# A change to a kernel

A Trainium2 kernel in raw Bass for eight cores. Each change is traced through the code before it is run; then its result is given, and at the end why.

## The inputs

From the reference program:

~~~python
D_MODEL = 1024
BATCH = 8
SEQ = 2048
DEPTH = 2
N_A_LAYERS = DEPTH // 2
N_B_LAYERS = DEPTH - N_A_LAYERS
HEAD_DIM = 64
RWKV_HEADS = D_MODEL // HEAD_DIM
DECAY_LORA = 64
AAA_LORA = 64
GATE_LORA = 160
ATTN_HEADS = D_MODEL // HEAD_DIM
KV_HEADS = 4
GROUP = ATTN_HEADS // KV_HEADS
WINDOW = 128
BLOCK = 128
D_FF = 2816
CONV_WIDTH = 3
RMS_EPS = 1e-6
GN_EPS = 64e-5
NEG_INF = -1e30
def setup_inputs(seed: int = 0) -> dict:
    key = jax.random.key(seed)
    ks = jax.random.split(key, 27)
    nrm = lambda k, shape, scale: jax.random.normal(k, shape, jnp.float32) * scale
    D, NA, NB = D_MODEL, N_A_LAYERS, N_B_LAYERS
    return {
        'x': nrm(ks[0], (BATCH, SEQ, D), 1.0),
        'norm_g': 1.0 + nrm(ks[1], (DEPTH, 4, D), 0.05),
        'mu': jax.random.uniform(ks[2], (NA, 6, D), jnp.float32),
        'w_rkv': nrm(ks[3], (NA, 3, D, D), D ** -0.5),
        'w_decay0': jax.random.uniform(ks[4], (NA, D), jnp.float32, -6.5, -1.5),
        'w_decay1': nrm(ks[5], (NA, D, DECAY_LORA), D ** -0.5),
        'w_decay2': nrm(ks[6], (NA, DECAY_LORA, D), 0.1 * DECAY_LORA ** -0.5),
        'a0': nrm(ks[7], (NA, D), 0.1),
        'a1': nrm(ks[8], (NA, D, AAA_LORA), D ** -0.5),
        'a2': nrm(ks[9], (NA, AAA_LORA, D), 0.5 * AAA_LORA ** -0.5),
        'g1': nrm(ks[10], (NA, D, GATE_LORA), D ** -0.5),
        'g2': nrm(ks[11], (NA, GATE_LORA, D), GATE_LORA ** -0.5),
        'k_k': 0.85 + nrm(ks[12], (NA, D), 0.05),
        'k_a': 1.0 + nrm(ks[13], (NA, D), 0.05),
        'r_k': nrm(ks[14], (NA, RWKV_HEADS, HEAD_DIM), 0.1),
        'gn_g': 1.0 + nrm(ks[15], (NA, D), 0.05),
        'gn_b': nrm(ks[16], (NA, D), 0.01),
        'w_o_rwkv': nrm(ks[17], (NA, D, D), D ** -0.5),
        'kv_g': 1.0 + nrm(ks[18], (D,), 0.05),
        'w_kv': nrm(ks[19], (D, 2 * KV_HEADS * HEAD_DIM), D ** -0.5),
        'w_q': nrm(ks[20], (NB, D, ATTN_HEADS * HEAD_DIM), D ** -0.5),
        'sinks': nrm(ks[21], (NB, ATTN_HEADS), 0.5),
        'w_o_attn': nrm(ks[22], (NB, ATTN_HEADS * HEAD_DIM, D), (ATTN_HEADS * HEAD_DIM) ** -0.5),
        'w_up': nrm(ks[23], (DEPTH, D, 2 * D_FF), D ** -0.5),
        'conv_w': nrm(ks[24], (DEPTH, CONV_WIDTH, 2 * D_FF), CONV_WIDTH ** -0.5),
        'conv_b': nrm(ks[25], (DEPTH, 2 * D_FF), 0.01),
        'w_down': nrm(ks[26], (DEPTH, D_FF, D), D_FF ** -0.5),
    }
~~~

## The kernel

This version passes the check below. Parts that the changes do not touch are left out, as marked.

~~~python
import numpy as np
import concourse.bass as bass
import concourse.mybir as mybir
from contextlib import ExitStack
from concourse.bass_utils import run_bass_kernel_spmd
F32 = mybir.dt.float32
BF16 = mybir.dt.bfloat16
AF = mybir.ActivationFunctionType
ALU = mybir.AluOpType
AX = mybir.AxisListType
T, D, DFF = 2048, 1024, 2816
NCST = 1352
# ... lines 13 to 19 left out
class Waits:
# ... lines 21 to 23 left out
    def wait_ge(self, sem, val):
        if self.done.get(id(sem), 0) < val:
            self.done[id(sem)] = val
            self.e.wait_ge(sem, val)
class KB:
    def __init__(self, nc, es, dram):
        self.nc, self.es, self.d = nc, es, dram
        self.arena = es.enter_context(nc.sbuf_tensor("arena", [128, ASZ // 4], F32))
        self.cst = es.enter_context(nc.sbuf_tensor("cst_sb", [128, NCST], F32))
# ... lines 33 to 41 left out
        self.ident = self.cst[:, 0:128]
# ... lines 43 to 45 left out
        self.blkf = self.cst[:, 512:640]
        self.eps_rms = self.cst[:, 1344:1345]
        self.eps_gn = self.cst[:, 1345:1346]
    def sem(self, name):
        if name not in self.sems:
            self.sems[name] = self.es.enter_context(self.nc.semaphore(name))
        return self.sems[name]
# ... lines 53 to 67 left out
    def bank(self, b, lo=0, hi=512):
        return self.pp[b // 2][:, (b % 2) * 512 + lo: (b % 2) * 512 + hi]
# ... lines 70 to 76 left out
    def run(self, pe=None, act=None, dve=None, pool=None, sp=None):
        with self.nc.Block() as block:
            if pe is not None:
                @block.tensor
                def _(e):
                    self.wpe.e = e
                    pe(e, self.wpe)
            if act is not None:
                @block.scalar
                def _(e):
                    self.wact.e = e
                    act(e, self.wact)
            if dve is not None:
                @block.vector
                def _(e):
                    self.wdve.e = e
                    dve(e, self.wdve)
            if pool is not None:
                @block.gpsimd
                def _(e):
                    self.wpool.e = e
                    pool(e, self.wpool)
            if sp is not None:
                @block.sync
                def _(e):
# ... lines 102 to 105 left out
def setup(k):
    d = k.d
    d_cst, v_set = k.sem("d_cst"), k.sem("v_set")
    def sp(e, w):
        e.dma_start(out=k.cst[:], in_=d["cst"][:, :]).then_inc(d_cst, 16)
        e.dma_start(out=k.par[:, 0:NPAR], in_=d["par"][:, :]).then_inc(d_cst, 16)
    def dve(e, w):
        w.wait_ge(d_cst, 32)
        e.tensor_copy(k.cstb[:], k.cst[:])
        e.tensor_scalar(k.par[:, NPAR:NPAR + 48], k.par[:, 64:112], -1.0, 1.0, ALU.mult, ALU.add)
        e.tensor_scalar(k.par[:, NPAR + 48:NPAR + 64], k.par[:, 112:128], 0.5, None, ALU.mult)
        e.tensor_scalar(k.par[:, NPAR + 64:NPAR + 72], k.par[:, 136:144], -2.0, 2.0, ALU.mult, ALU.add)
# ... lines 118 to 121 left out
def load_x(k, src, inst):
    k.wreset()
    xin = [k.walloc(D, F32) for _ in range(2)]
    d_xin = [k.sem("d_xin0"), k.sem("d_xin1")]
    p_lx, v_lx, a_lx = k.sem("p_lx"), k.sem("v_lx"), k.sem("a_lx")
# ... lines 127 to 133 left out
    def pe(e, w):
        for tt in range(16):
            n = base + tt
            w.wait_ge(d_xin[tt % 2], 16 * (n // 2 + 1))
            for half in range(2):
                w.wait_ge(v_lx if half == 0 else a_lx, n)
                for j in range(4):
                    c = half * 4 + j
                    ins = e.transpose(k.bank(6 + half, j * 128, (j + 1) * 128), xin[tt % 2][:, c * 128:(c + 1) * 128], k.ident)
# ... lines 143 to 149 left out
    def act(e, w):
        for tt in range(16):
            n = base + tt
            w.wait_ge(p_lx, 2 * n + 2)
            e.activation(k.xT[:, 4:8, tt * 128:(tt + 1) * 128],
                         k.bank(7).rearrange("p (c t) -> p c t", c=4), AF.Copy).then_inc(a_lx, 1)
    k.run(sp=sp, pe=pe, dve=dve, act=act)
def store_x(k, dst):
    k.wreset()
    xo = [k.walloc(D, F32) for _ in range(2)]
    d_xo = [k.sem("d_xo0"), k.sem("d_xo1")]
    p_sx, v_sx, a_sx = k.sem("p_sx"), k.sem("v_sx"), k.sem("a_sx")
    def pe(e, w):
        for tt in range(16):
            for half in range(2):
                w.wait_ge(v_sx if half == 0 else a_sx, tt)
                for j in range(4):
                    c = half * 4 + j
                    ins = e.transpose(k.bank(6 + half, j * 128, (j + 1) * 128), k.xT[:, c, tt * 128:(tt + 1) * 128], k.ident)
# ... lines 169 to 175 left out
    def act(e, w):
        for tt in range(16):
# ... lines 178 to 180 left out
            e.activation(xo[tt % 2][:, 512:1024], k.bank(7), AF.Copy).then_inc(a_sx, 1)
# ... lines 182 to 189 left out
def prenorm(k, gvec, tmp_off, inst):
# ... lines 191 to 194 left out
    a_sq, p_ss, a_rt, v_rs, v_h, g_h0 = (k.sem(n) for n in ("a_sq", "p_ss", "a_rt", "v_rs", "v_h", "g_h0"))
# ... lines 196 to 200 left out
    def act(e, w):
        for tg in range(4):
# ... lines 203 to 209 left out
            e.activation(t1, k.bank(7), AF.Sqrt, bias=k.eps_rms, scale=1.0 / D).then_inc(a_rt, 1)
    def pe(e, w):
        for tg in range(4):
# ... lines 213 to 218 left out
        for tg in range(4):
# ... lines 220 to 228 left out
class PostNorm:
    def __init__(self, k, off, gvec, inst):
# ... lines 231 to 236 left out
        self.p_pr, self.v_po, self.a_ps, self.p_ps, self.a_pt, self.v_pr, self.g_pm, self.v_px = (
            k.sem(n) for n in ("p_pr", "v_po", "a_ps", "p_ps", "a_pt", "v_pr", "g_pm", "v_px"))
# ... lines 239 to 251 left out
    def dve(self, e, w, tg):
# ... lines 253 to 258 left out
        for oc in range(8):
            w.wait_ge(self.g_pm, 8 * P + oc + 1)
            x = k.xT[:, oc, tg * 512:(tg + 1) * 512]
            e.scalar_tensor_tensor(x, self.o[:, oc, :], k.pcol(self.gvec, oc), x, ALU.mult, ALU.add).then_inc(self.v_px, 1)
        w.wait_ge(self.v_px, 8 * P + 8)
    def act(self, e, w, tg):
# ... lines 265 to 271 left out
        e.activation(self.t, k.bank(7), AF.Sqrt, bias=k.eps_rms, scale=1.0 / D).then_inc(self.a_pt, 1)
# ... lines 273 to 278 left out
def lora_weights(k, raw, la, lb, wd2a2, g2w, sel):
    d = k.d
    d_lw, g_lw = k.sem("d_lw"), k.sem("g_lw")
    def pool(e, w):
# ... lines 283 to 285 left out
        e.dma_start(out=wd2a2[0:64, :], in_=d["w_decay2"][:, :]).then_inc(d_lw, 16)
        e.dma_start(out=wd2a2[64:128, :], in_=d["a2"][:, :]).then_inc(d_lw, 16)
        e.dma_start(out=g2w[:, 0, :], in_=d["g2"][0:128, :]).then_inc(d_lw, 16)
        e.dma_start(out=g2w[0:32, 1, :], in_=d["g2"][128:160, :]).then_inc(d_lw, 16)
        e.dma_start(out=sel[0:8], in_=d["sel"][:, :].rearrange("r (b m) -> r b m", b=4)).then_inc(d_lw, 16)
# ... lines 291 to 299 left out
def rwkv(k):
    d, hT = k.d, k.hT
    k.zT = hT
    k.wreset(OFF_X)
    A = lambda n, dt: k.walloc(n, dt, OFF_H)
    la = A(8 * 288, BF16).rearrange("p (k f) -> p k f", k=8)
# ... lines 306 to 313 stand in the diff
    Tp = [A(512, BF16).rearrange("p (n s) -> p n s", n=8) for _ in range(2)]
    Sf = A(512, F32).rearrange("p (c i) -> p c i", c=8)
    Sb = [A(512, BF16).rearrange("p (c i) -> p c i", c=8) for _ in range(2)]
    St = A(128, F32).rearrange("p (c i) -> p c i", c=2)
    Wb = A(128, BF16).rearrange("p (c i) -> p c i", c=2)
    Ub = A(128, BF16).rearrange("p (c i) -> p c i", c=2)
    y = A(512, F32)
    ysq = A(512, BF16)
    d8 = A(8, F32)
    e8 = A(8, F32)
    rd8 = A(8, F32)
    rs8 = A(8, F32)
    rsT = A(128, F32)
# ... lines 327 to 333 stand in the diff
    mix = [A(8 * 512, BF16).rearrange("p (k t) -> p k t", k=8) for _ in range(3)]
    tok = [A(1536, BF16).rearrange("p (x n i) -> p x n i", x=3, n=8) for _ in range(5)]
    ab = [A(1024, BF16).rearrange("p (n t) -> p n t", n=8) for _ in range(4)]
    ak = [A(1024, BF16).rearrange("p (n t) -> p n t", n=8) for _ in range(4)]
    Tf = [A(512, BF16).rearrange("p (n t) -> p n t", n=8) for _ in range(4)]
    gq = A(6 * 512, BF16).rearrange("p (g t) -> p g t", g=6)
    Bz = A(6 * 512, F32).rearrange("p (g t) -> p g t", g=6)
    th = A(1024, F32)
    cum = A(512, F32)
    t3 = A(8 * 65, F32).rearrange("p (n t) -> p n t", n=8)
    t2 = A(512, F32)
    kksq = A(512, BF16)
# ... lines 346 to 351 stand in the diff
    scm = A(512, BF16)
    rdT = A(128, F32)
    raw = k.bf(OFF_Z, 8 * 288).rearrange("p (k f) -> p k f", k=8)
    lora_weights(k, raw, la, lb, wd2a2, g2w, sel)
    hs = [slice(0, 64), slice(64, 128)]
    CS = [slice(n * 64, (n + 1) * 64) for n in range(8)]
    abm = k.cstb[:, 128:256].unsqueeze(1).to_broadcast([128, 8, 128])
    akm = k.cstb[:, 256:384].unsqueeze(1).to_broadcast([128, 8, 128])
    mnm = k.cstb[:, 384:448].unsqueeze(1).to_broadcast([128, 8, 64])
    cen = k.cstb[:, 448:512]
    id64 = k.cstb[:, 1280:1344]
# ... lines 363 to 368 stand in the diff
    w0h, a0h, two_m, rkh, gng8 = (lambda c, v=v: dcol(v, c) for v in range(5))
    eight = lambda ap: ap.rearrange("p (n t) -> p n t", n=8)
    NU = 32
    SLOTS = range(-1, NU + 2)
# ... lines 373 to 380 stand in the diff
    p_vt, a_vt, p_bk, a_bk = (k.sem(n) for n in ("p_vt", "a_vt", "p_bk", "a_bk"))
    p_ab, v_ab, p_mn, v_mn, p_ak, v_ak, g_T0, p_X, a_X, p_T, v_T = (
        k.sem(n) for n in ("p_ab", "v_ab", "p_mn", "v_mn", "p_ak", "v_ak", "g_T0", "p_X", "a_X", "p_T", "v_T"))
    g_cm, g_S0, p_W, a_W, p_U, a_U, p_S, v_St, v_Sb, g_Sf, p_Y = (
        k.sem(n) for n in ("g_cm", "g_S0", "p_W", "a_W", "p_U", "a_U", "p_S", "v_St", "v_Sb", "g_Sf", "p_Y"))
    a_y, p_var, v_e8, g_rs, p_rT, a_rT, p_rs, v_t, g_z1, g_z = (k.sem(n) for n in ("a_y", "p_var", "v_e8", "g_rs", "p_rT", "a_rT", "p_rs", "v_t", "g_z1", "g_z"))
    def chain_done(group):
        return 8 * (group + 1)
    def pe(e, w):
        def proj(bk, i, v):
# ... lines 391 to 401 stand in the diff
                for kk in range(8):
                    e.matmul(out, la[:, kk, lo:hi], hT[:, kk, cur], start=kk == 0, stop=False)
                for kk in range(8):
                    ins = e.matmul(out, lb[:, kk, lo:hi], hT[:, kk, prev], start=False, stop=kk == 7)
                ins.then_inc(p_lo, 1)
        def logits(v):
            tg, c = v // 8, v % 8
            cf = slice(c * 128, (c + 1) * 128)
# ... lines 410 to 419 stand in the diff
            proj(7, 1, v).then_inc(p_k, 1)
        def receptance(v):
            w.wait_ge(a_th, v + 1)
            proj(6, 0, v).then_inc(p_r, 1)
        def key_norm(v):
            w.wait_ge(a_kk, 2 * v + 1)
            w.wait_ge(a_th, v + 1)
            for tb in range(4):
                ins = e.matmul(k.bank(5, 2 * tb, 2 * tb + 2), kksq[:, tb * 128:(tb + 1) * 128], hsel, start=True, stop=True)
            ins.then_inc(p_n8, 1)
        def key_turn(v):
            w.wait_ge(v_rd8, v + 1)
            e.transpose(k.bank(5, 128, 256)[0:8, :], rd8, k.ident).then_inc(p_dT, 1)
        def key_scale(v):
            w.wait_ge(a_dT, v + 1)
            for tb in range(4):
                ins = e.matmul(k.bank(5, tb * 128, (tb + 1) * 128), sel[0:8, tb, :], rdT[0:8, :], start=True, stop=True)
            ins.then_inc(p_d, 1)
        def value(v):
            w.wait_ge(v_bt, v + 1)
# ... lines 440 to 450 stand in the diff
            e.matmul(k.bank(6), k.blkb, rkr, start=True, stop=True).then_inc(p_bo, 1)
        def value_tokens(v):
            w.wait_ge(a_v, v + 1)
            for n in range(8):
                for h in range(2):
                    ins = e.matmul(k.bank(5)[hs[h], CS[n]], vfm[v % 2][hs[h], CS[n]], cen[hs[h], :], start=True, stop=True)
            ins.then_inc(p_vt, 1)
        def key_tokens(v):
            w.wait_ge(v_B, v + 1)
            w.wait_ge(v_bt, v + 1)
            w.wait_ge(g_kt, v + 1)
# ... lines 462 to 467 left out
        def matrices_b(u):
            b, r = bt[u % 2], ar[u % 5]
            w.wait_ge(v_bt, u + 1)
# ... lines 471 to 482 left out
        def matrices_k(u):
            w.wait_ge(g_kt, u + 1)
# ... lines 485 to 515 left out
        def step_w(s):
            q = s // 8
            if s % 8 == 0:
                w.wait_ge(v_ak, 2 * q + 2)
                w.wait_ge(a_vt, 2 * q + 2)
                w.wait_ge(a_bk, 2 * q + 2)
                w.wait_ge(v_T, 5 * (2 * q + 2))
                w.wait_ge(g_S0, 1)
            w.wait_ge(v_Sb, s)
            for j, u, n, c in units_of(s):
                for h in range(2):
                    out = BD[hs[h], j * 64:(j + 1) * 64]
                    e.matmul(out, ak[u % 4][hs[h], n, 0:64], tok[u % 5][hs[h], 0, n, :], start=True, stop=False)
                    ins = e.matmul(out, ar[u % 5][hs[h], n, 0, :], Sb[n % 2][hs[h], c, :], start=False, stop=True)
            ins.then_inc(p_W, 1)
        def step_u(s):
            w.wait_ge(a_W, s + 1)
            for j, u, n, c in units_of(s):
                for h in range(2):
                    ins = e.matmul(BD[hs[h], 128 + j * 64:128 + (j + 1) * 64], Tf[u % 4][hs[h], n, :], Wb[hs[h], j, :], start=True, stop=True)
            ins.then_inc(p_U, 1)
        def step_s(s):
            w.wait_ge(a_U, s + 1)
            for j, u, n, c in units_of(s):
                for h in range(2):
                    out = BD[hs[h], 256 + j * 64:256 + (j + 1) * 64]
# ... lines 542 to 548 stand in the diff
                    e.matmul(out, Sb[n % 2][hs[h], c, :], ar[u % 5][hs[h], n, 1, :], start=True, stop=False)
# ... lines 550 to 591 stand in the diff
            if a:
                gate(v)
                key_scale(v)
            if ch: step_w(s + 2)
            if b: level(u, 4)
            if ch: step_u(s + 2)
            if a: value(v)
            if b: level(u, 5)
            if ch: step_s(s + 2)
            if a: bonus(v)
            if ch: step_w(s + 3)
            if b: level(u, 6)
            if ch: step_u(s + 3)
            if a:
# ... lines 606 to 628 stand in the diff
            w.wait_ge(v_sc, v)
            w.wait_ge(v_m, v)
# ... lines 631 to 640 stand in the diff
            w.wait_ge(v_sc, v + 1)
            w.wait_ge(g_kt, v)
            w.wait_ge(g_kb, v)
            w.wait_ge(g_A, v)
            w.wait_ge(v_r, v)
            w.wait_ge(g_pc, v)
            e.activation(t3[:, :, 1:65], eight(cum), AF.Exp, scale=-0.5 * C0)
            e.activation(t2, cum, AF.Exp, bias=mln2, scale=0.5 * C0).then_inc(a_ex, 1)
        def key_turn(v):
            w.wait_ge(p_dT, v + 1)
# ... lines 651 to 657 stand in the diff
            w.wait_ge(v_bv, v - 1)
            e.activation(vfm[v % 2], k.bank(5), AF.Copy).then_inc(a_v, 1)
        def gate(v):
            g = v // 2
            w.wait_ge(p_g, v + 1)
            w.wait_ge(g_z, 2 * (g - 3) + 2)
            e.activation(gq[:, (g % 3) * 2 + v % 2, :], k.bank(7), AF.Identity, scale=gng8(v % 8)).then_inc(a_g, 1)
        def value_tokens(v):
            w.wait_ge(p_vt, v + 1)
            w.wait_ge(p_Y, chain_done((v - 5) // 2))
            e.activation(tok[v % 5][:, 0], eight(k.bank(5)), AF.Copy).then_inc(a_vt, 1)
        def key_tokens(v):
            w.wait_ge(p_bk, v + 1)
            e.activation(tok[v % 5][:, 1:3], k.bankb(7).rearrange("p (x n i) -> p x n i", x=2, n=8), AF.Copy).then_inc(a_bk, 1)
        def powers(u, s):
            w.wait_ge(p_X, 5 * u + s)
            if s < 5:
                e.activation(XX[s % 2].rearrange("p x n s -> p (x n s)"), AB[:, :], AF.Copy).then_inc(a_X, 1)
            else:
                e.activation(XX[s % 2][:, 1], eight(AB[:, 512:1024]), AF.Copy).then_inc(a_X, 1)
        def step_w(s):
            w.wait_ge(p_W, s + 1)
            e.activation(Wb.rearrange("p c i -> p (c i)"), BD[:, 0:128], AF.Copy, scale=-1.0).then_inc(a_W, 1)
        def step_u(s):
            w.wait_ge(p_U, s + 1)
            w.wait_ge(p_Y, s)
            e.activation(Ub.rearrange("p c i -> p (c i)"), BD[:, 128:256], AF.Copy).then_inc(a_U, 1)
        def output(m):
            w.wait_ge(p_Y, 4 * m + 4)
            w.wait_ge(p_var, m)
# ... lines 688 to 707 stand in the diff
            if b: powers(u, 3)
            if a:
                key_turn(v)
                gate(v)
            if ch: step_w(s + 2)
            if b: powers(u, 4)
            if ch: step_u(s + 2)
            if a: value(v)
            if b: powers(u, 5)
            if ch:
                step_w(s + 3)
                step_u(s + 3)
            if a:
# ... lines 721 to 737 stand in the diff
            for kk in range(8):
                if kk + 1 < 8:
                    w.wait_ge(v_mix, 8 * tg + kk)
                    delta(kk + 1)
                w.wait_ge(v_xx, 8 * tg + kk + 1)
                for i, mu in enumerate((0, 2, 3)):
# ... lines 744 to 751 stand in the diff
        def key(v):
            w.wait_ge(v_m, v + 1)
            w.wait_ge(p_k, v + 1)
            w.wait_ge(a_kk, 2 * v + 2)
            w.wait_ge(g_kt, v)
            w.wait_ge(v_rkr, v)
            e.tensor_tensor(k2, k.bank(7), rmb, ALU.mult).then_inc(v_k2, 1)
        def key_norm(v):
            w.wait_ge(p_n8, v + 1)
            w.wait_ge(v_rd8, v)
            e.tensor_scalar(d8, k.bank(5, 0, 8), 1e-24, None, ALU.max).then_inc(v_d8, 1)
            w.wait_ge(v_d8, v + 1)
            w.wait_ge(p_dT, v)
            e.reciprocal(rd8, d8).then_inc(v_rd8, 1)
        def key_scale(v):
            w.wait_ge(p_d, v + 1)
            w.wait_ge(g_kb, v + 1)
            w.wait_ge(p_bk, v - 1)
            e.tensor_tensor(bt[v % 2], k.bank(5), kkn, ALU.mult).then_inc(v_bt, 1)
        def receptance(v):
            w.wait_ge(p_r, v + 1)
            w.wait_ge(a_ex, v + 1)
            w.wait_ge(p_Y, chain_done((v - 5) // 2))
            e.tensor_tensor(ar[v % 5][:, :, 1, :], eight(k.bank(6)), t3[:, :, 1:65], ALU.mult).then_inc(v_r, 1)
            w.wait_ge(v_k2, v + 1)
            w.wait_ge(p_bo, v)
            e.scalar_tensor_tensor(rkr, k.bank(6), rkh(v % 8), k2, ALU.mult, ALU.mult).then_inc(v_rkr, 1)
        def bonus(v):
# ... lines 780 to 787 left out
            e.scalar_tensor_tensor(Bz[:, (g % 3) * 2 + v % 2, :], rmb, k.pcol(20, v % 8), k.bank(7), ALU.add, ALU.mult).then_inc(v_B, 1)
# ... lines 789 to 797 left out
        def factor(u, s):
# ... lines 799 to 805 left out
            e.tensor_tensor(out, eight(BC), Tp[s % 2], ALU.add).then_inc(v_T, 1)
        def step_s(s):
            q, n = s // 8, s % 8
            c = (2 * q) % 8
            w.wait_ge(p_S, s + 1)
            w.wait_ge(g_Sf, s)
            w.wait_ge(v_Sb, s)
            e.tensor_tensor(St, BD[:, 256:384].rearrange("p (c i) -> p c i", c=2), Sf[:, c:c + 2, :], ALU.add).then_inc(v_St, 1)
            w.wait_ge(v_St, s + 1)
            w.wait_ge(p_Y, s)
            w.wait_ge(g_pc, 2 * q + 2)
            e.tensor_tensor(Sb[(n + 1) % 2][:, c:c + 2, :], St, pcs[:, q % 3, :, n:n + 1].to_broadcast([128, 2, 64]), ALU.mult).then_inc(v_Sb, 1)
# ... lines 818 to 842 stand in the diff
            if a: receptance(v)
            if ch: step_s(s + 1)
            if a: key_scale(v)
            if b:
                factor(u, 4)
                factor(u, 5)
            if ch: step_s(s + 2)
# ... lines 850 to 855 stand in the diff
        def weights(v):
            w.wait_ge(p_v, v - 1)
            e.dma_start(out=wr[v % 2].rearrange("p i k f -> p (i k f)"), in_=d["w_rkv"][v % 8, :, :]).then_inc(d_wr[v % 2], 16)
        def one(u):
# ... lines 860 to 868 stand in the diff
            w.wait_ge(g_Sf, 8 * (g - 3) + 8)
            w.wait_ge(v_Sb, 8 * (g - 3) + 8)
            e.tensor_copy(pcs[:, g % 3, v % 2, :], t3[:, :, 64]).then_inc(g_pc, 1)
        def products(v):
            w.wait_ge(a_kk, 2 * v + 2)
# ... lines 874 to 880 stand in the diff
            w.wait_ge(p_bk, v - 1)
            w.wait_ge(p_ak, v - 1)
            e.tensor_tensor(kt[v % 2], k2, t2, ALU.mult).then_inc(g_kt, 1)
            w.wait_ge(g_kka, v + 1)
            e.tensor_tensor(kkn, kkn, t2, ALU.mult).then_inc(g_kb, 1)
        def variance(m):
            w.wait_ge(v_e8, m + 1)
            w.wait_ge(p_rT, m)
            e.tensor_tensor(rs8, e8, mhalf, ALU.pow).then_inc(g_rs, 1)
        def step_s(s):
            q, n = s // 8, s % 8
            c = (2 * q) % 8
            w.wait_ge(v_St, s + 1)
            w.wait_ge(g_pc, 2 * q + 2)
            e.tensor_tensor(Sf[:, c:c + 2, :], St, pcs[:, q % 3, :, n:n + 1].to_broadcast([128, 2, 64]), ALU.mult).then_inc(g_Sf, 1)
        def output(m):
            q = m // 2
            c, g = (2 * q) % 8, (q % 3) * 2
            ts = slice((m % 2) * 256, (m % 2 + 1) * 256)
            tb = (q // 4) * 512 + (m % 2) * 256
            yv = y.rearrange("p (c t) -> p c t", c=2)
            w.wait_ge(v_t, m + 1)
            w.wait_ge(a_g, 2 * q + 2)
            e.tensor_tensor(yv, yv, gq[:, g:g + 2, ts], ALU.mult).then_inc(g_z1, 1)
            w.wait_ge(g_z1, m + 1)
            w.wait_ge(v_B, 2 * q + 2)
            w.wait_ge(v_mix, 8 * (q // 4) + 8)
            w.wait_ge(p_lo, 3 * (q // 4) + 3)
            e.tensor_tensor(k.zT[:, c:c + 2, tb:tb + 256], yv, Bz[:, g:g + 2, ts], ALU.add).then_inc(g_z, 1)
# ... lines 910 to 913 left out
        e.memset(Sf, 0.0)
        e.memset(Sb[0], 0.0).then_inc(g_S0, 1)
        w.wait_ge(g_S0, 1)
        weights(0)
        for u in SLOTS:
# ... lines 919 to 929 stand in the diff
            if ch:
                step_s(s + 1)
                step_s(s + 2)
                step_s(s + 3)
        variance(NU - 1)
        output(NU - 1)
        w.wait_ge(g_z, NU)
    k.run(pe=pe, act=act, dve=dve, pool=pool)
def rwkv_out(k, x_src):
# ... lines 939 to 942 left out
    d_wo = k.sem("d_wo")
    def pool(e, w):
        e.dma_start(out=wo, in_=rows(k.d["w_o_rwkv"][:, :])).then_inc(d_wo, 16)
        for tg in range(4):
# ... lines 947 to 949 left out
        for tg in range(4):
            pn.pe(e, w, wo, k.zT[:, :, tg * 512:(tg + 1) * 512], tg)
    def act(e, w):
        for tg in range(4):
            pn.act(e, w, tg)
    def dve(e, w):
        for tg in range(4):
            pn.dve(e, w, tg)
    k.run(pe=pe, act=act, dve=dve, pool=pool)
def ffn(k, l):
# ... lines 960 to 964 left out
    wdn = [k.walloc(22 * 128, BF16).rearrange("p (k f) -> p k f", k=22) for _ in range(2)]
    TOP = k.wtop
    cw = lambda kk, ch: k.par[:, 176 + (l * 3 + kk) * 44 + ch: 176 + (l * 3 + kk) * 44 + ch + 1]
    cb = lambda ch: k.par[:, 440 + l * 44 + ch: 440 + l * 44 + ch + 1]
# ... lines 969 to 973 left out
def ffn_up(k, l, hf, G, halo, wdn, cw, cb):
    d, hT = k.d, k.hT
    NW, PF = 8, 5
    wup = [k.walloc(8 * 128, BF16).rearrange("p (k f) -> p k f", k=8) for _ in range(NW)]
    cv = [k.walloc(1024, F32) for _ in range(4)]
    ga = [k.walloc(1024, F32) for _ in range(2)]
    d_wup = [k.sem("d_wup%d" % i) for i in range(NW)]
    d_wdn = [k.sem("d_wdn0"), k.sem("d_wdn1")]
    p_up, a_cv, v_c1, v_c2, v_c3, v_cv, a_ge, g_G = (
        k.sem(n) for n in ("p_up", "a_cv", "v_c1", "v_c2", "v_c3", "v_cv", "a_ge", "g_G"))
# ... lines 984 to 986 left out
    def pool(e, w):
        def load(n):
            N = inst * 44 + n
# ... lines 990 to 1004 left out
    def pe(e, w):
        for n in range(44):
            N = inst * 44 + n
# ... lines 1008 to 1016 left out
    def act(e, w):
        for n in range(44):
            N, i, ch = inst * 44 + n, n // 2, chan(n)
# ... lines 1020 to 1024 left out
            e.activation(cv[n % 4], banks(n), AF.Identity, bias=cb(ch), scale=cw(2, ch)).then_inc(a_cv, 1)
# ... lines 1026 to 1029 left out
    def dve(e, w):
        for n in range(44):
            N, ch, C, ps = inst * 44 + n, chan(n), cv[n % 4], banks(n)
            w.wait_ge(a_cv, N + 1)
            e.scalar_tensor_tensor(C[:, 1:1024], ps[:, 0:1023], cw(1, ch), C[:, 1:1024], ALU.mult, ALU.add).then_inc(v_c1, 1)
            w.wait_ge(v_c1, N + 1)
            ins = e.scalar_tensor_tensor(C[:, 2:1024], ps[:, 0:1022], cw(0, ch), C[:, 2:1024], ALU.mult, ALU.add)
            if hf == 0:
                e.tensor_copy(halo[:, ch, :], ps[:, 1022:1024]).then_inc(v_cv, 1)
            else:
# ... lines 1040 to 1042 left out
                e.scalar_tensor_tensor(C[:, 0:2], halo[:, ch, :], cw(0, ch), C[:, 0:2], ALU.mult, ALU.add).then_inc(v_c3, 1)
                w.wait_ge(v_c3, m + 1)
                e.scalar_tensor_tensor(C[:, 0:1], halo[:, ch, 1:2], cw(1, ch), C[:, 0:1], ALU.mult, ALU.add).then_inc(v_cv, 1)
        w.wait_ge(v_cv, inst * 44 + 44)
    k.run(pe=pe, act=act, dve=dve, pool=pool)
def ffn_down(k, l, hf, G, wdn):
    d = k.d
    o_sb = k.walloc(8 * 1024, F32).rearrange("p (c t) -> p c t", c=8)
    osq = [k.walloc(512, BF16) for _ in range(4)]
    pn_t = k.walloc(1024, F32)
    pn_r = k.walloc(1024, F32)
    d_wdn = [k.sem("d_wdn0"), k.sem("d_wdn1")]
    p_dn, v_do, a_dq, p_ds, a_dt, v_dr, g_dm, v_dx = (
        k.sem(n) for n in ("p_dn", "v_do", "a_dq", "p_ds", "a_dt", "v_dr", "g_dm", "v_dx"))
# ... lines 1057 to 1088 left out
    def act(e, w):
# ... lines 1090 to 1096 left out
        for g in range(2):
            w.wait_ge(p_ds, 2 * (base + 7) + g + 1)
            e.activation(pn_t[:, g * 512:(g + 1) * 512], k.bank(6 + g), AF.Sqrt, bias=k.eps_rms, scale=1.0 / D).then_inc(a_dt, 1)
    def dve(e, w):
# ... lines 1101 to 1104 left out
        for g in range(2):
# ... lines 1106 to 1109 left out
            for oc in range(8):
                x = k.xT[:, oc, tg * 512:(tg + 1) * 512]
                w.wait_ge(g_dm, 8 * f + oc + 1)
                e.scalar_tensor_tensor(x, o_sb[:, oc, gs], k.pcol(gvec, oc), x, ALU.mult, ALU.add).then_inc(v_dx, 1)
        w.wait_ge(v_dx, 8 * (2 * inst + 2))
    k.run(pe=pe, act=act, dve=dve, pool=pool)
def shared_kv(k):
# ... lines 1117 to 1123 left out
    d_wkv, g_wkd, p_kv, v_kv, a_kv = (k.sem(n) for n in ("d_wkv", "g_wkd", "p_kv", "v_kv", "a_kv"))
# ... lines 1125 to 1130 left out
    def pe(e, w):
        w.wait_ge(g_wkd, 1)
        for j in range(32):
            kvh, tg, tb = j // 4, j % 4, j - 16
# ... lines 1135 to 1139 left out
            for kk in range(8):
                if j < 16:
                    ins = e.matmul(k.bank(j % 4), wkd[:, kk, kvh, :], hT[:, kk, 1 + tg * 512: 1 + (tg + 1) * 512], start=kk == 0, stop=kk == 7)
                else:
                    ins = e.matmul(k.bank(4 + j % 4, 0, 256), hT[:, kk, 1 + tb * 128: 1 + (tb + 1) * 128], wkv[:, kk, 256:512],
# ... lines 1145 to 1154 left out
    def act(e, w):
        for j in range(1, 32, 2):
            w.wait_ge(p_kv, j + 1)
            if j < 16:
                e.activation(k.kT[:, j // 4, (j % 4) * 512:(j % 4 + 1) * 512], k.bank(j % 4), AF.Copy).then_inc(a_kv, 1)
            else:
                e.activation(k.vtok[:, j - 16, :], k.bank(4 + j % 4, 0, 256), AF.Copy).then_inc(a_kv, 1)
        w.wait_ge(a_kv, 16)
    k.run(pe=pe, act=act, dve=dve, pool=pool)
def queries(k, qT, wo, wq):
    d, hT = k.d, k.hT
    d_woa, d_wq, p_q, v_q, a_q = k.sem("d_woa"), [k.sem("d_wq0"), k.sem("d_wq1")], k.sem("p_q"), k.sem("v_q"), k.sem("a_q")
# ... lines 1167 to 1190 left out
    def act(e, w):
        for j in range(1, 32, 2):
            w.wait_ge(p_q, j + 1)
            e.activation(qT[:, j // 4, (j % 4) * 512:(j % 4 + 1) * 512], k.bank(j % 8), AF.Copy).then_inc(a_q, 1)
        w.wait_ge(a_q, 16)
    k.run(pe=pe, act=act, dve=dve, pool=pool)
def attn(k):
# ... lines 1198 to 1202 left out
    wq = [k.walloc(8 * 128, BF16).rearrange("p (k f) -> p k f", k=8) for _ in range(2)]
# ... lines 1204 to 1206 left out
    ssb = [k.walloc(260, F32) for _ in range(ND)]
    Pb = [k.walloc(260, BF16) for _ in range(ND)]
    PT = [k.walloc(256, BF16).rearrange("p (j q) -> p j q", j=2) for _ in range(ND)]
    sm = [k.walloc(8, F32) for _ in range(ND)]
    otok = [k.walloc(1024, BF16) for _ in range(2)]
    oT = k.walloc(8 * 512, BF16).rearrange("p (c t) -> p c t", c=8)
    pn = PostNorm(k, OFF_H, 5, 1)
    amask, amask0 = k.cst[:, 768:1024], k.cst[:, 1024:1280]
    sinks = k.par[:, 528:544]
    NU = 256
    d_woa, p_sc, v_sc2, g_sk, v_mx, a_P, v_rd, p_PT, a_PT, p_o, v_o, p_oT, a_oT = (
        k.sem(n) for n in ("d_woa", "p_sc", "v_sc2", "g_sk", "v_mx", "a_P", "v_rd", "p_PT", "a_PT", "p_o", "v_o", "p_oT", "a_oT"))
    def pe(e, w):
# ... lines 1220 to 1246 left out
        def tail(b):
            w.wait_ge(v_o, 16 * (b + 1))
            w.wait_ge(a_PT, min(16 * (b + 1) + 1, NU))
# ... lines 1250 to 1254 left out
            if b % 4 == 3:
                w.wait_ge(a_oT, 2 * (b + 1))
                w.wait_ge(v_sc2, min(16 * (b + 1) + 2, NU))
                pn.pe(e, w, wo, oT, b // 4)
        w.wait_ge(d_woa, 16)
        for step in range(NU + 2):
            if step < NU:
                scores(step)
            if 0 <= step - 1 < NU:
# ... lines 1264 to 1268 left out
    def dve(e, w):
        for step in range(NU + 2):
            if step < NU:
# ... lines 1272 to 1276 left out
                e.scalar_tensor_tensor(ssb[u][:, 0:256], k.bank(i % 4, 0, 256), 0.125, amask0 if b == 0 else amask,
                                       ALU.mult, ALU.add).then_inc(v_sc2, 1)
# ... lines 1279 to 1281 left out
            if 0 <= step - 1 < NU:
# ... lines 1283 to 1296 left out
    def act(e, w):
        for step in range(NU + 2):
            if 0 <= step - 1 < NU:
# ... lines 1300 to 1305 left out
                e.activation(Pb[u][:, 0:257], ssb[u][:, 0:257], AF.Exp, bias=sm[u][:, 1:2], accum_out=sm[u][:, 2:3]).then_inc(a_P, 1)
# ... lines 1307 to 1309 left out
                e.activation(PT[u], k.bankb(4 + i % 2, 0, 256).rearrange("p (j q) -> p j q", j=2), AF.Copy).then_inc(a_PT, 1)
            if step >= 2 and (step - 2) % 16 == 15:
# ... lines 1312 to 1314 left out
                for half in range(2):
                    w.wait_ge(p_oT, 2 * b + half + 1)
                    e.activation(oT[:, half * 4:(half + 1) * 4, (b % 4) * 128:(b % 4 + 1) * 128],
                                 k.bankb(4 + half, 0, 512).rearrange("p (c t) -> p c t", c=4), AF.Copy).then_inc(a_oT, 1)
                if b % 4 == 3:
                    pn.act(e, w, b // 4)
    def pool(e, w):
        for step in range(NU + 2):
            if step < NU:
# ... lines 1324 to 1330 left out
def build():
# ... lines 1332 to 1335 left out
    din("x", [T, D]); din("cst", [128, NCST]); din("par", [128, NPAR]); din("sel", [8, 512])
# ... lines 1337 to 1400 left out
def kernel(**inputs):
# ... lines 1402 to 1405 left out
    cst = make_consts()
    par = make_par(inp)
    shared = {
        "cst": cst, "par": par, "sel": make_sel(),
# ... lines 1410 to 1421 left out
~~~

## The check

Each version is built for the chip and then run in the instruction-level simulator with its race detector on. The run must end, and the outputs must be finite and agree with the reference within bounds. A version can fail by a data race, a semaphore race, a deadlock, NaN or inf, wrong values, a read of memory that it has not written, or a refusal by the build. The simulator fills memory that was never written with NaN and refuses most reads of bytes that still belong to an earlier tile.

## Change 1, to the kernel above

~~~diff
--- before.py
+++ after.py
@@ -306,8 +306,8 @@
     lb = A(8 * 288, BF16).rearrange("p (k f) -> p k f", k=8)
     wd2a2 = A(1024, BF16)
     g2w = A(2 * 1024, BF16).rearrange("p (c f) -> p c f", c=2)
-    wa = A(512, BF16)
-    sg = A(2 * 512, BF16).rearrange("p (c t) -> p c t", c=2)
+    wa = [A(512, BF16) for _ in range(2)]
+    sg = [A(2 * 512, BF16).rearrange("p (c t) -> p c t", c=2) for _ in range(2)]
     wr = [A(24 * 128, BF16).rearrange("p (i k f) -> p i k f", i=3, k=8) for _ in range(2)]
     XX = [A(1024, BF16).rearrange("p (x n s) -> p x n s", x=2, n=8) for _ in range(2)]
     XT0 = A(512, BF16).rearrange("p (n s) -> p n s", n=8)
@@ -327,7 +327,6 @@
     sel = A(512, F32).rearrange("p (b m) -> p b m", b=4)
     pcs = A(48, F32).rearrange("p (g j n) -> p g j n", g=3, j=2)
     ar = [A(1024, BF16).rearrange("p (n w t) -> p n w t", n=8, w=2) for _ in range(5)]
-    xx = [A(512, F32) for _ in range(2)]
     bt = [A(512, BF16) for _ in range(2)]
     k.wreset(OFF_Z)
     A = lambda n, dt: k.walloc(n, dt, ASZ)
@@ -346,6 +345,7 @@
     rmb = A(512, F32)
     kkn = A(512, F32)
     k2 = A(512, F32)
+    xx = [kkn, k2]
     vfm = [A(512, BF16) for _ in range(2)]
     rkr = A(512, BF16)
     kt = [A(512, BF16) for _ in range(2)]
@@ -363,6 +363,7 @@
     id64b = id64.unsqueeze(1).to_broadcast([128, 8, 64])
     hsel = k.blkb[:, 0:128:64]
     mhalf = k.cst[:, 1346:1347].to_broadcast([128, 8])
+    one_col = k.cst[:, 640:641]
     mln2 = k.cst[:, 1347:1348]
     eps64 = float(64 * 64e-5)
     dcol = lambda v, c: k.par[:, NPAR + 48 + 8 * v + c: NPAR + 49 + 8 * v + c]
@@ -373,8 +374,8 @@
     AB = k.pp[0]
     BC, BD, BE = k.bank(2), k.bank(3), k.bank(4)
     d_wr = [k.sem("d_wr0"), k.sem("d_wr1")]
-    p_lo, a_lo, v_sg, v_xx, v_mix = (k.sem(n) for n in ("p_lo", "a_lo", "v_sg", "v_xx", "v_mix"))
-    p_wa, a_th, g_th, v_sc, a_ex, g_pc = (k.sem(n) for n in ("p_wa", "a_th", "g_th", "v_sc", "a_ex", "g_pc"))
+    p_lo, a_lo, v_xx, v_mix = (k.sem(n) for n in ("p_lo", "a_lo", "v_xx", "v_mix"))
+    p_wa, a_th, a_t1, v_sc, a_ex, g_pc = (k.sem(n) for n in ("p_wa", "a_th", "a_t1", "v_sc", "a_ex", "g_pc"))
     p_k, a_kk, p_n8, v_d8, v_rd8, p_dT, a_dT, p_d, v_m, v_k2 = (k.sem(n) for n in ("p_k", "a_kk", "p_n8", "v_d8", "v_rd8", "p_dT", "a_dT", "p_d", "v_m", "v_k2"))
     g_A, g_kka, g_kb, v_bt, g_kt, p_r, v_r, v_rkr = (k.sem(n) for n in ("g_A", "g_kka", "g_kb", "v_bt", "g_kt", "p_r", "v_r", "v_rkr"))
     p_v, a_v, p_g, a_g, p_bo, v_bv, v_B = (k.sem(n) for n in ("p_v", "a_v", "p_g", "a_g", "p_bo", "v_bv", "v_B"))
@@ -391,11 +392,10 @@
             for kk in range(8):
                 ins = e.matmul(k.bank(bk), wr[v % 2][:, i, kk, :], mix[i][:, kk, :], start=kk == 0, stop=kk == 7)
             return ins
-        def hidden(tg, v, u):
+        def hidden(tg, v):
             cur, prev = slice(1 + tg * 512, 513 + tg * 512), slice(tg * 512, tg * 512 + 512)
             w.wait_ge(a_vt, v)
             w.wait_ge(v_bv, v)
-            w.wait_ge(v_t, u - 2)
             w.wait_ge(a_bk, v)
             for bk, lo, hi in ((5, 0, 128), (6, 128, 256), (7, 256, 288)):
                 out = k.bank(bk)[0:hi - lo, :]
@@ -410,10 +410,9 @@
             w.wait_ge(a_vt, v)
             w.wait_ge(a_lo, 3 * tg + 3)
             w.wait_ge(v_bv, v)
-            e.matmul(k.bank(5), wd2a2[0:64, cf], wa[0:64, :], start=True, stop=True)
-            e.matmul(k.bank(6), wd2a2[64:128, cf], wa[64:128, :], start=True, stop=True).then_inc(p_wa, 1)
-        def key(v, u):
-            w.wait_ge(v_t, u - 2)
+            e.matmul(k.bank(5), wd2a2[0:64, cf], wa[tg % 2][0:64, :], start=True, stop=True)
+            e.matmul(k.bank(6), wd2a2[64:128, cf], wa[tg % 2][64:128, :], start=True, stop=True).then_inc(p_wa, 1)
+        def key(v):
             w.wait_ge(v_mix, 8 * (v // 8) + 8)
             w.wait_ge(d_wr[v % 2], 16 * (v // 2 + 1))
             w.wait_ge(a_bk, v)
@@ -440,11 +439,10 @@
             proj(5, 2, v).then_inc(p_v, 1)
         def gate(v):
             cf = slice((v % 8) * 128, (v % 8 + 1) * 128)
-            w.wait_ge(v_sg, v // 8 + 1)
             w.wait_ge(v_k2, v + 1)
             w.wait_ge(a_kk, 2 * v + 2)
-            e.matmul(k.bank(7), g2w[:, 0, cf], sg[:, 0, :], start=True, stop=False)
-            e.matmul(k.bank(7), g2w[0:32, 1, cf], sg[0:32, 1, :], start=False, stop=True).then_inc(p_g, 1)
+            e.matmul(k.bank(7), g2w[:, 0, cf], sg[v // 8 % 2][:, 0, :], start=True, stop=False)
+            e.matmul(k.bank(7), g2w[0:32, 1, cf], sg[v // 8 % 2][0:32, 1, :], start=False, stop=True).then_inc(p_g, 1)
         def bonus(v):
             w.wait_ge(v_rkr, v + 1)
             w.wait_ge(v_r, v + 1)
@@ -542,7 +540,7 @@
                     e.matmul(out, tok[u % 5][hs[h], 1, n, :], Ub[hs[h], j, :], start=True, stop=False)
                     ins = e.matmul(out, tok[u % 5][hs[h], 2, n, :], tok[u % 5][hs[h], 0, n, :], start=False, stop=True)
             ins.then_inc(p_S, 1)
-            w.wait_ge(a_y, s // 4)
+            w.wait_ge(v_t, s // 4)
             for j, u, n, c in units_of(s):
                 for h in range(2):
                     out = BE[hs[h], j * 256 + (n % 4) * 64:j * 256 + (n % 4 + 1) * 64]
@@ -550,42 +548,40 @@
                     e.matmul(out, Ub[hs[h], j, :], ab[u % 4][hs[h], n, 64:128], start=False, stop=False)
                     ins = e.matmul(out, tok[u % 5][hs[h], 0, n, :], ak[u % 4][hs[h], n, 64:128], start=False, stop=True)
             ins.then_inc(p_Y, 1)
-        def variance(m, v):
+        def variance(m):
             w.wait_ge(a_y, m + 1)
-            w.wait_ge(a_bk, min(v, NU))
             for tb in range(4):
-                ins = e.matmul(k.bank(7, 2 * tb, 2 * tb + 2), ysq[:, tb * 128:(tb + 1) * 128], hsel, start=True, stop=True)
+                ins = e.matmul(k.bank(4, 2 * tb, 2 * tb + 2), ysq[:, tb * 128:(tb + 1) * 128], hsel, start=True, stop=True)
             ins.then_inc(p_var, 1)
         def output_turn(m):
             w.wait_ge(g_rs, m + 1)
-            e.transpose(k.bank(7, 128, 256)[0:8, :], rs8, k.ident).then_inc(p_rT, 1)
+            e.transpose(k.bank(4, 128, 256)[0:8, :], rs8, k.ident).then_inc(p_rT, 1)
         def output_scale(m):
             w.wait_ge(a_rT, m + 1)
             for tb in range(4):
-                ins = e.matmul(k.bank(7, tb * 128, (tb + 1) * 128), sel[0:8, tb, :], rsT[0:8, :], start=True, stop=True)
+                ins = e.matmul(k.bank(4, tb * 128, (tb + 1) * 128), sel[0:8, tb, :], rsT[0:8, :], start=True, stop=True)
             ins.then_inc(p_rs, 1)
+        hidden(0, 0)
         for u in SLOTS:
             v, b, a, ch = u + 1, 0 <= u < NU, u + 1 < NU, u >= 2
             s = 4 * (u - 2)
             if b: matrices_b(u)
-            if u >= 3: variance(u - 3, v)
+            if a: logits(v)
             if ch: step_w(s)
+            if a: key(v)
+            if u >= 3: variance(u - 3)
             if b: matrices_k(u)
-            if a and v % 8 > 0: logits(v)
+            if ch: step_u(s)
             if u >= 3: output_turn(u - 3)
-            if ch: step_u(s)
             if b: level(u, 1)
+            if a: receptance(v)
             if u >= 3: output_scale(u - 3)
-            if a and v % 8 == 0:
-                hidden(v // 8, v, u)
-                logits(v)
-            if ch: step_s(s)
-            if a: key(v, u)
-            if ch: step_w(s + 1)
+            if ch:
+                step_s(s)
+                step_w(s + 1)
             if b: level(u, 2)
-            if a: receptance(v)
+            if a: key_norm(v)
             if ch: step_u(s + 1)
-            if a: key_norm(v)
             if b: level(u, 3)
             if a: key_turn(v)
             if ch: step_s(s + 1)
@@ -606,23 +602,21 @@
                 value_tokens(v)
                 key_tokens(v)
             if ch: step_s(s + 3)
-        variance(NU - 1, NU)
+            if a and v % 8 == 7 and v < 31: hidden(v // 8 + 1, v + 1)
+        variance(NU - 1)
         output_turn(NU - 1)
         output_scale(NU - 1)
     def act(e, w):
-        def hidden(tg, v):
-            w.wait_ge(p_wa, v)
+        def hidden(tg):
+            w.wait_ge(p_wa, 8 * (tg - 1))
+            w.wait_ge(p_g, 8 * (tg - 1))
             w.wait_ge(p_lo, 3 * tg + 1)
-            e.activation(wa[0:64, :], k.bank(5)[0:64, :], AF.Tanh)
-            e.activation(wa[64:128, :], k.bank(5)[64:128, :], AF.Copy).then_inc(a_lo, 1)
-            w.wait_ge(v_sc, v)
-            w.wait_ge(v_m, v)
-            w.wait_ge(g_kka, v)
+            e.activation(wa[tg % 2][0:64, :], k.bank(5)[0:64, :], AF.Tanh)
+            e.activation(wa[tg % 2][64:128, :], k.bank(5)[64:128, :], AF.Copy).then_inc(a_lo, 1)
             w.wait_ge(p_lo, 3 * tg + 2)
-            e.activation(th[:, 0:512], k.bank(6), AF.Tanh, scale=0.5).then_inc(a_lo, 1)
+            e.activation(sg[tg % 2][:, 0, :], k.bank(6), AF.Sigmoid).then_inc(a_lo, 1)
             w.wait_ge(p_lo, 3 * tg + 3)
-            e.activation(th[0:32, 512:1024], k.bank(7)[0:32, :], AF.Tanh, scale=0.5).then_inc(a_lo, 1)
-            w.wait_ge(v_sg, tg + 1)
+            e.activation(sg[tg % 2][0:32, 1, :], k.bank(7)[0:32, :], AF.Sigmoid).then_inc(a_lo, 1)
         def rates(v):
             c = v % 8
             w.wait_ge(p_wa, v + 1)
@@ -631,10 +625,13 @@
             w.wait_ge(g_kka, v)
             e.activation(th[:, 0:512], k.bank(5), AF.Tanh, bias=w0h(c), scale=0.5)
             e.activation(th[:, 512:1024], k.bank(6), AF.Tanh, bias=a0h(c), scale=0.5).then_inc(a_th, 1)
+            w.wait_ge(a_th, v + 1)
+            e.activation(th, th, AF.Identity, bias=one_col).then_inc(a_t1, 1)
         def key_square(v):
             w.wait_ge(p_k, v + 1)
             w.wait_ge(p_n8, v)
             w.wait_ge(v_bt, v)
+            w.wait_ge(v_mix, 8 * (v // 8) + 8)
             e.activation(kksq, k.bank(7), AF.Square, scale=k.pcol(16, v % 8)).then_inc(a_kk, 1)
             e.activation(kkn, k.bank(7), AF.Identity, scale=k.pcol(16, v % 8)).then_inc(a_kk, 1)
         def decays(v):
@@ -651,7 +648,7 @@
             e.activation(rdT[0:8, :], k.bank(5, 128, 256)[0:8, :], AF.Copy).then_inc(a_dT, 1)
         def output_turn(m):
             w.wait_ge(p_rT, m + 1)
-            e.activation(rsT[0:8, :], k.bank(7, 128, 256)[0:8, :], AF.Copy).then_inc(a_rT, 1)
+            e.activation(rsT[0:8, :], k.bank(4, 128, 256)[0:8, :], AF.Copy).then_inc(a_rT, 1)
         def value(v):
             w.wait_ge(p_v, v + 1)
             w.wait_ge(p_vt, v - 1)
@@ -688,20 +685,17 @@
             w.wait_ge(g_z, m)
             e.activation(y, BE, AF.Copy)
             e.activation(ysq, BE, AF.Square).then_inc(a_y, 1)
+        hidden(0)
         for u in SLOTS:
             v, b, a, ch = u + 1, 0 <= u < NU, u + 1 < NU, u >= 2
             s = 4 * (u - 2)
+            if a: rates(v)
             if ch: step_w(s)
-            if a and v % 8 > 0: rates(v)
+            if a: key_square(v)
+            if ch: step_u(s)
             if u >= 3: output_turn(u - 3)
-            if ch: step_u(s)
+            if a: decays(v)
             if b: powers(u, 1)
-            if a and v % 8 == 0:
-                hidden(v // 8, v)
-                rates(v)
-            if a:
-                key_square(v)
-                decays(v)
             if ch: step_w(s + 1)
             if b: powers(u, 2)
             if ch: step_u(s + 1)
@@ -721,17 +715,16 @@
                 value_tokens(v)
                 key_tokens(v)
             if ch: output(u - 2)
+            if a and v % 8 == 7 and v < 31: hidden(v // 8 + 1)
         output_turn(NU - 1)
     def dve(e, w):
-        def hidden(tg):
-            w.wait_ge(a_lo, 3 * tg + 2)
-            w.wait_ge(p_g, 8 * tg)
-            e.tensor_scalar(sg[:, 0, :], th[:, 0:512], 1.0, 0.5, ALU.add, ALU.mult)
-            w.wait_ge(a_lo, 3 * tg + 3)
-            e.tensor_scalar(sg[0:32, 1, :], th[0:32, 512:1024], 1.0, 0.5, ALU.add, ALU.mult).then_inc(v_sg, 1)
         def mixed(tg):
             cur, prev = slice(1 + tg * 512, 513 + tg * 512), slice(tg * 512, tg * 512 + 512)
             w.wait_ge(p_v, 8 * tg)
+            w.wait_ge(g_kb, 8 * tg)
+            w.wait_ge(g_kt, 8 * tg)
+            w.wait_ge(v_bt, 8 * tg)
+            w.wait_ge(v_rkr, 8 * tg)
             def delta(kk):
                 e.tensor_tensor(xx[kk % 2], hT[:, kk, prev], hT[:, kk, cur], ALU.subtract).then_inc(v_xx, 1)
             delta(0)
@@ -744,8 +737,9 @@
                     ins = e.scalar_tensor_tensor(mix[i][:, kk, :], xx[kk % 2], k.pcol(8 + mu, kk), hT[:, kk, cur], ALU.mult, ALU.add)
                 ins.then_inc(v_mix, 1)
         def scan(v):
-            w.wait_ge(g_th, v + 1)
+            w.wait_ge(a_t1, v + 1)
             w.wait_ge(a_ex, v)
+            w.wait_ge(g_S0, 1)
             e.tensor_tensor_scan(cum, scm, th[:, 0:512], 0.0, ALU.mult, ALU.add).then_inc(v_sc, 1)
             w.wait_ge(v_B, v)
             e.tensor_scalar(rmb, th[:, 512:1024], k.pcol(17, v % 8), two_m(v % 8), ALU.mult, ALU.add).then_inc(v_m, 1)
@@ -818,25 +812,23 @@
         def variance(m):
             w.wait_ge(p_var, m + 1)
             w.wait_ge(g_rs, m)
-            e.tensor_scalar(e8, k.bank(7, 0, 8), eps64, None, ALU.add).then_inc(v_e8, 1)
+            e.tensor_scalar(e8, k.bank(4, 0, 8), eps64, None, ALU.add).then_inc(v_e8, 1)
         def normalise(m):
             w.wait_ge(p_rs, m + 1)
             w.wait_ge(a_y, m + 1)
-            e.tensor_tensor(y, k.bank(7), y, ALU.mult).then_inc(v_t, 1)
+            e.tensor_tensor(y, k.bank(4), y, ALU.mult).then_inc(v_t, 1)
+        mixed(0)
         for u in SLOTS:
             v, b, a, ch = u + 1, 0 <= u < NU, u + 1 < NU, u >= 2
             s = 4 * (u - 2)
             if b: matrices_b(u)
             if u >= 3: variance(u - 3)
             if b: matrices_k(u)
-            if a and v % 8 > 0: scan(v)
+            if a:
+                scan(v)
+                key(v)
             if u >= 3: normalise(u - 3)
-            if a and v % 8 == 0:
-                hidden(v // 8)
-                mixed(v // 8)
-                scan(v)
             if ch: step_s(s)
-            if a: key(v)
             if b: factor(u, 2)
             if a: key_norm(v)
             if b: factor(u, 3)
@@ -850,6 +842,7 @@
             if a: bonus(v)
             if b: factor(u, 6)
             if ch: step_s(s + 3)
+            if a and v % 8 == 7 and v < 31: mixed(v // 8 + 1)
         variance(NU - 1)
         normalise(NU - 1)
     def pool(e, w):
@@ -860,9 +853,6 @@
             w.wait_ge(v_ab, u + 1)
             w.wait_ge(p_T, 5 * u)
             e.tensor_tensor(Tp[0], ab[u % 4][:, :, 0:64], id64b, ALU.add).then_inc(g_T0, 1)
-        def rates(v):
-            w.wait_ge(a_th, v + 1)
-            e.tensor_scalar(th, th, 1.0, None, ALU.add).then_inc(g_th, 1)
         def chunk_decay(v):
             g = v // 2
             w.wait_ge(a_ex, v + 1)
@@ -874,7 +864,7 @@
             w.wait_ge(a_ex, v + 1)
             w.wait_ge(p_Y, chain_done((v - 5) // 2))
             e.tensor_tensor(ar[v % 5][:, :, 0, :], eight(kkn), t3[:, :, 0:64], ALU.mult).then_inc(g_A, 1)
-            w.wait_ge(g_th, v + 1)
+            w.wait_ge(a_t1, v + 1)
             w.wait_ge(g_A, v + 1)
             e.tensor_tensor(kkn, kkn, th[:, 512:1024], ALU.mult).then_inc(g_kka, 1)
             w.wait_ge(v_k2, v + 1)
@@ -919,11 +909,10 @@
             v, b, a, ch = u + 1, 0 <= u < NU, u + 1 < NU, u >= 2
             s = 4 * (u - 2)
             if u + 2 < NU: weights(u + 2)
+            if b: one(u)
             if u >= 3: variance(u - 3)
-            if b: one(u)
-            if a: rates(v)
+            if u >= 3: output(u - 3)
             if ch: step_s(s)
-            if u >= 3: output(u - 3)
             if a:
                 chunk_decay(v)
                 products(v)
~~~

### Trace

1. Hunks in order.
- `wa`, `sg` become lists of two. `xx` loses its own 4096 bytes and becomes `[kkn, k2]`.
- `one_col = k.cst[:, 640:641]` is new. Semaphores `v_sg` and `g_th` go and `a_t1` comes.
- PE: `hidden`, `logits`, `key` and `gate` lose waits and index `wa`/`sg` by `tg % 2`.
- PE: `step_s` waits `v_t` instead of `a_y`; `variance`, `output_turn` and `output_scale` move from bank 7 to bank 4; `hidden` moves to the end of slots v = 7, 15, 23; the slot order changes.
- ACT: `hidden` uses Sigmoid into `sg`; `rates` adds 1 in place; `key_square` waits `v_mix`; reordered.
- DVE: `hidden` is gone; `mixed` has four more waits and moves; `scan` waits `a_t1` and `g_S0`; `key` is earlier; `variance`/`normalise` read bank 4.
- Pool: `rates` is gone, `products` waits `a_t1`, `output` precedes `step_s`.

2. Space. `wa` adds 1024 bytes and `sg` 2048; `xx` frees 4096. All three sit in the same region bounded by `OFF_H`, so it shrinks by 1024. The `OFF_Z` region gains nothing.

3. Bank 4 is `BE`, where the outputs accumulate. Does the variance work meet outputs of the next group?
- Group m: the last `step_s` increments `p_Y` to 4m+4; ACT `output(m)` reads `BE` twice and increments `a_y`; PE `variance(m)` waits `a_y, m + 1`, then writes columns 0:8.
- DVE reads them and increments `v_e8`; Pool increments `g_rs`; PE `output_turn` waits `g_rs, m + 1`; ACT copies and increments `a_rT`; PE `output_scale` waits it and writes all 512 columns with `start=True`; DVE `normalise` waits `p_rs` and increments `v_t`.
- The next group's first write, s = 4(m+1), waits `v_t >= m+1`. At slot 2, s = 0 waits 0; at slot 33, s = 124 waits 31. Every pair of engines on bank 4 is ordered, so it closes on `w.wait_ge(v_t, s // 4)`.
- Each `start=True` clears bits only when no group in that bank is open: `variance` comes after all of `step_s(s+3)`, and its own groups are single matmuls.

4. Bank 7 without the variance. Old waits on `v_t, u - 2` and `a_bk, min(v, NU)` guarded it. Users now are `key`, `gate`, `key_tokens` and `hidden`. `key(v)` waits `a_bk, v`, the last reader of v-1. ACT and DVE do not read together: DVE `key` waits `a_kk, 2v+2`. `gate` waits both `v_k2` and `a_kk`. Closed.

5. `hidden` at a boundary, u = 6, v = 7, call `hidden(1, 8)`.
- It waits `a_vt` 8, `v_bv` 8 and `a_bk` 8; each is raised by v = 7 work earlier in that slot on ACT or DVE. Banks 5, 6, 7 are free.
- ACT `hidden(1)` waits `p_lo` 4, 5, 6 and raises `a_lo` to 6. PE `logits(8)` waits 6 before writing banks 5 and 6, and `key(8)` on bank 7 follows on the same queue.
- `gate(8)` has lost `v_sg`, but `sg[1]` is written by the second and third `a_lo` increments, already awaited by `logits(8)`.
- Overwrite: tg = 2 writes slot 0 after `p_wa` 8 and `p_g` 8, the last readers for tg = 0. tg = 0 waits on -8, which is skipped; tg = 3 uses 16. The condition `v < 31` gives tg = 1, 2, 3, so all four are made.
- Sigmoid equals the old 0.5(tanh(x/2)+1), and `th` is no longer touched, so the dropped waits on `v_sc`, `v_m`, `g_kka` have no subject there.

6. `xx` over `kkn` and `k2`: can `mixed(1)` overwrite live data?
- It waits `g_kb`, `g_kt`, `v_bt`, `v_rkr` at 8. `kkn` is read last by `key_scale` (`v_bt`), after Pool's `g_kb`. `k2` is read by `kt` (`g_kt`) and by `rkr` (`v_rkr`). `mix` is read last by `value(7)`, `p_v` 8.
- In the other direction, ACT writes `kkn` for v = 8 after the new `v_mix` 16. DVE writes `k2` after `p_k` 9, and PE `key(8)` waited `v_mix` 16. The final `v_mix` completes after the last reads of `xx`. Closed.
- `mixed(0)` fills both before any read; within the pair, `v_mix, 8 * tg + kk` protects reuse.

7. `th + 1` now on ACT. `a_th` is awaited by the same engine before the in-place Identity, then `a_t1`. Readers `scan` and `products` wait `a_t1, v + 1`. The overwrite for v+1 still waits `v_sc`, `v_m`, `g_kka`. The fp32 [128,1] bias is a legal ACT operand. Its value lies in a left-out constant; the column follows `blkf` (512:640) and precedes the mask at 768, and its name says one. This cannot be settled from the printed lines.

8. What did the removed `g_th` carry? It told DVE that Pool's start-up memsets were over. `scan` now waits `g_S0, 1`, raised by the last memset. The Trainium skill's GPSIMD page lets cores run apart between Pool instructions, yet completion needs all eight cores and each core takes its instructions in turn, so that increment covers the earlier memsets. ACT's `t3` writes follow through `v_sc`.
It also told DVE that `one(u)` was finished. DVE `factor` reads `Tp`; its waits and PE `level`'s are left out, so no guess is made about them.

9. Deadlock, slot u = 6 (s = 16, m = 3).
- PE: `matrices_b`, `logits(7)`, `step_w(16)`, `key(7)`, `variance(3)` (`a_y` 4, from slot 5), `matrices_k`, `step_u` (`a_W` 17).
- ACT: `rates` needs `p_wa`, then `step_w`, `key_square` (`p_k` 8), `step_u`, `output_turn`, `decays` (`v_sc` 8).
- DVE: `matrices_b`, `variance(3)` (`p_var` 4), `matrices_k`, `scan(7)` (`a_t1` 8), `key(7)` (`a_kk` 16), `normalise(3)` (`p_rs` 4), `step_s(16)`.
- Pool: `one(6)`, `variance(3)` (`v_e8` 4), `output(3)` (`v_t` 4), `step_s(16)` (`v_St` 17), `products(7)`.
- PE `output_turn` needs Pool `variance(3)`, which needs DVE `variance(3)`. PE `output_scale` needs `a_rT` 4, which ACT gives before `decays`. PE `step_s(16)` raises `p_S` before its `v_t` wait, and that wait is met because `output_scale` was already issued. ACT `output(4)` needs `g_z` 4, given by Pool `output(3)`. No cycle appears.
- Slot -1 has `mixed(0)`, `hidden(0)` ahead on their queues with zero waits; the tail runs `variance(31)`, `output_turn`, `output_scale` with `a_y` 32 from slot 33.

10. `zT` over `hT`: `output` waits `v_mix` and `p_lo` for its own token group. Group tg writes columns up to 512(tg+1)-1, while `hidden(tg+1)` and `mixed(tg+1)` read from 512(tg+1). Group tg+1's writes wait for both. Earlier `hidden` only helps.

11. Weighing. No printed line shows a fault. The riskiest new access is the normalisation in bank 4 between two output groups, closed by `w.wait_ge(v_t, s // 4)`; next is `xx` on `kkn`/`k2`, closed by the four waits in `mixed` and `v_mix` in `key_square`. What remains is the unseen value at column 640 and the unseen waits of `factor` and `level`. The forecast is a pass.

Verdict before the run: it passes the check (chance of passing: 83 in 100).

### Result

The version passed the check. It also gave the right result on a Trainium2 chip.

## Why change 1 passed

A near version failed with a data race:

~~~text
RaceCondition: Single-core race (core 0)
READ(arena) without proper synchronization with prior op WRITE(arena) which is Pool instruction #27, but this READ is only synchronized with Pool instructions through #26.
Prior Instruction I-23293 :  PL Memset out=[dt.bfloat16@arena_set+99936:[[100832, 128], [1, 512]]] mode=Const constant=16256  update:S[g_cm]++1
[cut]
~~~

From that version to this one:

~~~diff
--- before.py
+++ after.py
@@ -740,4 +740,5 @@
             w.wait_ge(a_t1, v + 1)
             w.wait_ge(a_ex, v)
+            w.wait_ge(g_S0, 1)
             e.tensor_tensor_scan(cum, scm, th[:, 0:512], 0.0, ALU.mult, ALU.add).then_inc(v_sc, 1)
             w.wait_ge(v_B, v)
~~~

The place most likely to break was ordering that came free with the removed Pool `rates`. Its `.then_inc(g_th, 1)` stood on the Pool queue after the start-up memsets, so DVE's old `w.wait_ge(g_th, v + 1)` in `scan` also told DVE that those memsets were over. With `w.wait_ge(a_t1, v + 1)` the add runs on ACT, and ACT's chain up to there awaits none of those memsets.

The near version differs only by lacking `w.wait_ge(g_S0, 1)` in `scan`. Its message names a Pool memset with constant 16256, 512 elements, increment `g_cm`, read from `arena` by an instruction synchronized only through Pool #26, one short of #27. The constant is the bf16 pattern of 1.0 and the width is that of `scm`, so the memset is likely the fill of the scan's mask and the reader likely the first `tensor_tensor_scan`; the message cuts off before the reader, and the memset's line is not printed.

`g_S0` is raised by `e.memset(Sb[0], 0.0)`, evidently later on the Pool queue, so the wait covers that write. The message and the repair give the rule: with no barrier between, a read on another engine needs a wait, directly or through a chain of waits, on the writer's increment or on that of a later compute instruction or drain of the writer's engine.

The other reuses hold by printed waits: bank 4 by `w.wait_ge(v_t, s // 4)`, `xx` by the four waits in `mixed` and by `v_mix` in `key_square`.

The trace in hindsight. The forecast was right. Step 8 decided it: it found that `g_th` carried the memsets and closed that on `g_S0, 1`; the near run confirms it. Its remark that each core takes instructions in turn fits the GPSIMD page.

Step 11 ranked the risks wrongly: "The riskiest new access is the normalisation in bank 4"; the run points to the scan's read after the lost `g_th`.

Step 1 is false about `logits`: it keeps its three waits, on `a_vt`, `a_lo` and `v_bv`, and only its `wa` index changes. Step 4 closed bank 7 too early: DVE `bonus` also reads `k.bank(7)`, the gate that ACT `gate` reads, and the waits of `bonus` are left out, so the printed wait in DVE `key` does not show that ACT and DVE never read that bank together. Step 9's "zero waits" holds only for the waits on earlier tokens: ACT `hidden(0)` still waits for `p_lo` 1 to 3.

Step 2's 1024 net bytes recount correctly (1024 + 2048 − 4096), and step 3's 31 for s = 124 does too.

Step 7 guessed the value in column 640 and step 8 left `factor` and `level` open; the pass settles both for the simulator, and the correct chip result supports the column's value. Step 5's bank reuse after `v_bv` and step 8's placing of the earlier memsets partly rest on left-out lines.

To carry over. When work moves from one engine to another and its semaphore is replaced, list everything earlier on the old engine's queue that the old wait also covered, such as start-up memsets, and check that some wait still reaches each.
